# Final-norm weights broadcast on chip through the PE, with the last expert batch's down-projection loads split more finely and their waits rearranged

A Trainium2 kernel in raw Bass, reviewed for correctness before it was run.

## The reference

~~~python
import math
import jax, jax.numpy as jnp
from jax import lax
import numpy as np
D_MODEL = 1024
BATCH = 1
SEQ = 256
DEPTH = 1
N_META = 16
NORM_EPS = 1e-6
DA_HEADS = 8
DA_HEAD_DIM = 64
DA_V_DIM = 2 * DA_HEAD_DIM
DA_QK = DA_HEADS * 2 * DA_HEAD_DIM
DA_V = DA_HEADS * DA_V_DIM
Q_BLOCK = 128
ALIBI_SLOPES = tuple(2.0 ** (-8.0 * (h + 1) / DA_HEADS) for h in range(DA_HEADS))
DN_HEADS = 8
DN_HEAD_DIM = 128
DN_QK = DN_HEADS * DN_HEAD_DIM
DN_V = DN_HEADS * DN_HEAD_DIM
DN_CONV = 4
DN_CHUNK = 64
N_GROUPS = 4
EXPERTS_PER_GROUP = 8
N_EXPERTS = N_GROUPS * EXPERTS_PER_GROUP
D_EXPERT = 256
TOP_K = 2
IN_SIZES = (DA_QK, DA_QK, DA_V, DN_QK, DN_QK, DN_V, DN_V, DN_HEADS, DN_HEADS, D_MODEL, D_MODEL)
IN_OFFSETS = tuple(int(s) for s in np.cumsum(IN_SIZES)[:-1])
W_IN_COLS = int(sum(IN_SIZES))
kernel_name = "hybrid_diffattn_gdn_hmoe_block"
F32 = jnp.float32
def rms_norm(x, w):
    xf = x.astype(F32)
    y = xf * lax.rsqrt(jnp.mean(xf * xf, axis=-1, keepdims=True) + NORM_EPS)
    return (y * w.astype(F32)).astype(x.dtype)
def l2_normalize(x):
    return x * lax.rsqrt(jnp.sum(x * x, axis=-1, keepdims=True) + 1e-6)
def differential_attention(q, k, v, lq1, lk1, lq2, lk2, subln_w, lambda_init):
    B, L, _ = q.shape
    n_blk = -(-L // Q_BLOCK)
    Lp = n_blk * Q_BLOCK
    pad = ((0, 0), (0, Lp - L), (0, 0))
    qb = jnp.pad(q, pad).reshape(B, n_blk, Q_BLOCK, DA_HEADS, 2, DA_HEAD_DIM)
    qb = jnp.moveaxis(qb, 1, 0)
    kk = jnp.pad(k, pad).reshape(B, Lp, DA_HEADS, 2, DA_HEAD_DIM)
    vv = jnp.pad(v, pad).reshape(B, Lp, DA_HEADS, DA_V_DIM)
    lam = (jnp.exp(jnp.sum(lq1.astype(F32) * lk1.astype(F32)))
           - jnp.exp(jnp.sum(lq2.astype(F32) * lk2.astype(F32))) + lambda_init)
    slopes = jnp.asarray(ALIBI_SLOPES, dtype=F32)[:, None, None]
    k_pos = jnp.arange(Lp, dtype=jnp.int32)
    scale = DA_HEAD_DIM ** -0.5
    def attend_block(args):
        q_blk, start = args
        q_pos = start + jnp.arange(Q_BLOCK, dtype=jnp.int32)
        dist = (q_pos[:, None] - k_pos[None, :]).astype(F32)
        bias = jnp.where(dist >= 0, -slopes * dist, -jnp.inf)
        s = jnp.einsum('bqhmd,bkhmd->bhmqk', q_blk, kk, preferred_element_type=F32) * scale
        p = jax.nn.softmax(s + bias[None, :, None], axis=-1)
        w = p[:, :, 0] - lam * p[:, :, 1]
        return jnp.einsum('bhqk,bkhe->bqhe', w.astype(vv.dtype), vv, preferred_element_type=F32)
    starts = jnp.arange(n_blk, dtype=jnp.int32) * Q_BLOCK
    o = lax.map(attend_block, (qb, starts))
    o = jnp.moveaxis(o, 0, 1).reshape(B, Lp, DA_HEADS, DA_V_DIM)[:, :L]
    o = rms_norm(o, subln_w) * (1.0 - lambda_init)
    return o.reshape(B, L, DA_V).astype(v.dtype)
def chunk_gated_delta_rule(q, k, v, beta, g):
    B, Lc, H, _ = q.shape
    dv = v.shape[-1]
    C = DN_CHUNK
    N = Lc // C
    def to_chunks(t):
        return jnp.moveaxis(t.reshape((B, N, C, H) + t.shape[3:]), 3, 1)
    q, k, v, beta, g = (to_chunks(t) for t in (q, k, v, beta, g))
    gc = jnp.cumsum(g, axis=-1)
    incl = jnp.tril(jnp.ones((C, C), dtype=bool))
    strict = jnp.tril(jnp.ones((C, C), dtype=bool), -1)
    diff = gc[..., :, None] - gc[..., None, :]
    decay = jnp.where(incl, jnp.exp(jnp.where(incl, diff, 0.0)), 0.0)
    kb = k * beta[..., None]
    A = jnp.where(strict, jnp.einsum('bhnid,bhnjd->bhnij', kb, k) * decay, 0.0)
    eye = jnp.eye(C, dtype=F32)
    T = lax.linalg.triangular_solve(A + eye, jnp.broadcast_to(eye, A.shape),
                                    left_side=True, lower=True, unit_diagonal=True)
    u = jnp.einsum('bhnij,bhnje->bhnie', T, v * beta[..., None])
    w = jnp.einsum('bhnij,bhnjd->bhnid', T, kb * jnp.exp(gc)[..., None])
    qk = jnp.einsum('bhnid,bhnjd->bhnij', q, k) * decay
    q_dec = q * jnp.exp(gc)[..., None]
    k_dec = k * jnp.exp(gc[..., -1:] - gc)[..., None]
    g_tot = jnp.exp(gc[..., -1])
    xs = tuple(jnp.moveaxis(t, 2, 0) for t in (u, w, q_dec, k_dec, qk, g_tot))
    def step(S, inp):
        u_n, w_n, qd_n, kd_n, qk_n, gt_n = inp
        v_new = u_n - jnp.einsum('bhcd,bhde->bhce', w_n, S)
        o_n = jnp.einsum('bhcd,bhde->bhce', qd_n, S) + jnp.einsum('bhij,bhje->bhie', qk_n, v_new)
        S = S * gt_n[..., None, None] + jnp.einsum('bhcd,bhce->bhde', kd_n, v_new)
        return S, o_n
    S0 = jnp.zeros((B, H, q.shape[-1], dv), dtype=F32)
    _, o = lax.scan(step, S0, xs)
    o = jnp.moveaxis(o, 0, 2)
    return jnp.moveaxis(o, 1, 3).reshape(B, Lc, H, dv)
def gated_deltanet(q, k, v, gate, beta_logit, a_logit, conv_w, A_log, dt_bias, norm_w):
    B, L, _ = q.shape
    qkv = jnp.concatenate([q, k, v], axis=-1)
    ch = qkv.shape[-1]
    qkv = lax.conv_general_dilated(qkv, conv_w[:, None, :].astype(qkv.dtype), (1,), [(DN_CONV - 1, 0)],
                                   dimension_numbers=('NWC', 'WIO', 'NWC'), feature_group_count=ch)
    qkv = jax.nn.silu(qkv.astype(F32))
    qc, kc, vc = jnp.split(qkv, [DN_QK, 2 * DN_QK], axis=-1)
    qc = l2_normalize(qc.reshape(B, L, DN_HEADS, DN_HEAD_DIM)) * (DN_HEAD_DIM ** -0.5)
    kc = l2_normalize(kc.reshape(B, L, DN_HEADS, DN_HEAD_DIM))
    vc = vc.reshape(B, L, DN_HEADS, DN_HEAD_DIM)
    beta = jax.nn.sigmoid(beta_logit.astype(F32))
    g = -jnp.exp(A_log.astype(F32)) * jax.nn.softplus(a_logit.astype(F32) + dt_bias.astype(F32))
    front = (-N_META) % DN_CHUNK
    total = front + L
    back = (-total) % DN_CHUNK
    def pad(t):
        return jnp.pad(t, ((0, 0), (front, back)) + ((0, 0),) * (t.ndim - 2))
    o = chunk_gated_delta_rule(pad(qc), pad(kc), pad(vc), pad(beta), pad(g))[:, front:front + L]
    o = rms_norm(o, norm_w) * jax.nn.silu(gate.astype(F32).reshape(B, L, DN_HEADS, DN_HEAD_DIM))
    return o.reshape(B, L, DN_V).astype(gate.dtype)
def hierarchical_moe(x, wg_r, bg_r, we_r, be_r, w_gate, w_up, w_down):
    B, L, D = x.shape
    xt = x.reshape(B * L, D)
    g_prob = jax.nn.softmax((xt @ wg_r).astype(F32) + bg_r.astype(F32), axis=-1)
    g_w, g_i = lax.top_k(g_prob, 1)
    e_logit = ((xt @ we_r).astype(F32) + be_r.astype(F32)).reshape(-1, N_GROUPS, EXPERTS_PER_GROUP)
    e_logit = jnp.einsum('tg,tge->te', jax.nn.one_hot(g_i[:, 0], N_GROUPS, dtype=F32), e_logit)
    e_prob = jax.nn.softmax(e_logit, axis=-1)
    e_w, e_i = lax.top_k(e_prob, TOP_K)
    e_w = e_w / jnp.sum(e_w, axis=-1, keepdims=True)
    weights = g_w * e_w
    expert_ids = g_i * EXPERTS_PER_GROUP + e_i
    combine = jnp.sum(jax.nn.one_hot(expert_ids, N_EXPERTS, dtype=F32) * weights[..., None], axis=1)
    y = jnp.zeros((B * L, D), dtype=F32)
    for e in range(N_EXPERTS):
        h = jax.nn.silu(xt @ w_gate[e]) * (xt @ w_up[e])
        y = y + combine[:, e:e + 1] * (h @ w_down[e]).astype(F32)
    return y.reshape(B, L, D).astype(x.dtype)
def setup_inputs(seed: int = 0) -> dict:
    key = jax.random.key(seed)
    ks = jax.random.split(key, 26)
    nrm = jax.random.normal
    Ld = DEPTH
    dt = jnp.exp(jax.random.uniform(ks[11], (Ld, DN_HEADS)) * (math.log(0.1) - math.log(0.001)) + math.log(0.001))
    return {
        "x": nrm(ks[0], (BATCH, SEQ, D_MODEL), F32),
        "meta_tokens": nrm(ks[1], (N_META, D_MODEL), F32),
        "norm1_w": 1.0 + 0.02 * nrm(ks[2], (Ld, D_MODEL), F32),
        "w_in": nrm(ks[3], (Ld, D_MODEL, W_IN_COLS), F32) * D_MODEL ** -0.5,
        "lambda_q1": 0.1 * nrm(ks[4], (Ld, DA_HEAD_DIM), F32),
        "lambda_k1": 0.1 * nrm(ks[5], (Ld, DA_HEAD_DIM), F32),
        "lambda_q2": 0.1 * nrm(ks[6], (Ld, DA_HEAD_DIM), F32),
        "lambda_k2": 0.1 * nrm(ks[7], (Ld, DA_HEAD_DIM), F32),
        "da_subln_w": 1.0 + 0.02 * nrm(ks[8], (Ld, DA_V_DIM), F32),
        "dn_conv_w": nrm(ks[9], (Ld, DN_CONV, 2 * DN_QK + DN_V), F32) * DN_CONV ** -0.5,
        "dn_A_log": jnp.log(jax.random.uniform(ks[10], (Ld, DN_HEADS), F32, 1.0, 16.0)),
        "dn_dt_bias": dt + jnp.log(-jnp.expm1(-dt)),
        "dn_norm_w": 1.0 + 0.02 * nrm(ks[12], (Ld, DN_HEAD_DIM), F32),
        "w_branch_attn": nrm(ks[13], (Ld, DA_V, D_MODEL), F32) * DA_V ** -0.5,
        "w_branch_dn": nrm(ks[14], (Ld, DN_V, D_MODEL), F32) * DN_V ** -0.5,
        "w_out": nrm(ks[15], (Ld, D_MODEL, D_MODEL), F32) * D_MODEL ** -0.5,
        "norm2_w": 1.0 + 0.02 * nrm(ks[16], (Ld, D_MODEL), F32),
        "router_group_w": nrm(ks[17], (Ld, D_MODEL, N_GROUPS), F32) * D_MODEL ** -0.5,
        "router_group_b": 0.01 * nrm(ks[18], (Ld, N_GROUPS), F32),
        "router_expert_w": nrm(ks[19], (Ld, D_MODEL, N_EXPERTS), F32) * D_MODEL ** -0.5,
        "router_expert_b": 0.01 * nrm(ks[20], (Ld, N_EXPERTS), F32),
        "expert_w_gate": nrm(ks[21], (Ld, N_EXPERTS, D_MODEL, D_EXPERT), F32) * D_MODEL ** -0.5,
        "expert_w_up": nrm(ks[22], (Ld, N_EXPERTS, D_MODEL, D_EXPERT), F32) * D_MODEL ** -0.5,
        "expert_w_down": nrm(ks[23], (Ld, N_EXPERTS, D_EXPERT, D_MODEL), F32) * D_EXPERT ** -0.5,
        "final_norm_w": 1.0 + 0.02 * nrm(ks[24], (D_MODEL,), F32),
    }
def reference(x, meta_tokens, norm1_w, w_in, lambda_q1, lambda_k1, lambda_q2, lambda_k2, da_subln_w,
              dn_conv_w, dn_A_log, dn_dt_bias, dn_norm_w, w_branch_attn, w_branch_dn, w_out, norm2_w,
              router_group_w, router_group_b, router_expert_w, router_expert_b,
              expert_w_gate, expert_w_up, expert_w_down, final_norm_w):
    B = x.shape[0]
    meta = jnp.broadcast_to(meta_tokens[None].astype(x.dtype), (B, N_META, D_MODEL))
    h = jnp.concatenate([meta, x], axis=1)
    for layer in range(DEPTH):
        lambda_init = 0.8 - 0.6 * math.exp(-0.3 * layer)
        u = rms_norm(h, norm1_w[layer])
        proj = jnp.einsum('bld,dn->bln', u, w_in[layer])
        (a_q, a_k, a_v, d_q, d_k, d_v, d_gate, d_beta, d_a, gate_a, gate_d) = jnp.split(proj, IN_OFFSETS, axis=-1)
        y_a = differential_attention(a_q, a_k, a_v, lambda_q1[layer], lambda_k1[layer], lambda_q2[layer],
                                     lambda_k2[layer], da_subln_w[layer], lambda_init)
        y_d = gated_deltanet(d_q, d_k, d_v, d_gate, d_beta, d_a, dn_conv_w[layer], dn_A_log[layer],
                             dn_dt_bias[layer], dn_norm_w[layer])
        y_a = jnp.einsum('ble,ed->bld', y_a, w_branch_attn[layer])
        y_d = jnp.einsum('ble,ed->bld', y_d, w_branch_dn[layer])
        mixed = jax.nn.sigmoid(gate_a) * y_a + jax.nn.sigmoid(gate_d) * y_d
        h = h + jnp.einsum('bld,de->ble', mixed, w_out[layer])
        h = h + hierarchical_moe(rms_norm(h, norm2_w[layer]), router_group_w[layer], router_group_b[layer],
                                 router_expert_w[layer], router_expert_b[layer], expert_w_gate[layer],
                                 expert_w_up[layer], expert_w_down[layer])
    h = rms_norm(h, final_norm_w)
    return h[:, N_META:]
_drawn_inputs = setup_inputs
def setup_inputs(seed=0):
    import zlib
    import numpy as np
    out = dict(_drawn_inputs(seed))
    spreads = {}
    factors = {'router_group_b': 2.936,
     'router_expert_b': 4.521,
     'final_norm_w': 8.165,
     'da_subln_w': 3.626,
     'dn_norm_w': 5.31,
     'norm2_w': 3.045}
    for name, (base, spread) in spreads.items():
        noise = np.random.default_rng([zlib.crc32(name.encode()), seed]).standard_normal(out[name].shape)
        drawn = base * np.exp(spread * noise) if base else spread * noise
        out[name] = __import__('jax').numpy.asarray(drawn.astype(out[name].dtype))
    for name, factor in factors.items():
        out[name] = (out[name] * factor).astype(out[name].dtype)
    return out
~~~

## The kernel before

This version passed the check below.

Parts that the change does not touch are left out, as marked.

~~~python
from contextlib import ExitStack
import math
import concourse.bass as bass
from concourse import mybir
P = 128
D = 1024
NC = D // P
Q = P // 2
META = 16
SEQ = 256
L = META + SEQ
TT = SEQ // P
H = 8
SCALE = 64 ** -0.5
LAMBDA_INIT = 0.8 - 0.6 * math.exp(-0.3 * 0)
EPS = 1e-6
NEG = -1e30
CONV = 4
N_GROUPS, PER_GROUP, N_EXPERTS, D_EXPERT = 4, 8, 32, 256
EPB = 4
N_BATCH = N_EXPERTS // EPB
CAP = P // EPB
UNIT = 2048
SLOTS = 12
TWINS = (0, 1, 2, 3, 4, 5, 6, 8, 9, 10, 11)
NSS = 3 * H
# ... lines 27 to 29 left out
ALU = mybir.AluOpType
ACT = mybir.ActivationFunctionType
AX = mybir.AxisListType.X
W_COL = dict(aq=0, ak=1024, av=2048, dq=3072, dk=4096, dv=5120, gate=6144, ga=7184, gb=8208)
BA_COL = 7168
KINDS = ["ak", "av", "aq", "dq", "dk", "dv", "gate", "ga", "ya", "gb", "yd", "out"]
TILES = [(kind, j) for kind in KINDS for j in range(8)]
FIRST = {kind: 8 * i for i, kind in enumerate(KINDS)}
SPLIT = [n for n, (kind, _) in enumerate(TILES) if kind != "out"]
AHEAD = 2
NSPLIT = AHEAD + 2
LONG_LEAD = range(FIRST["aq"], FIRST["gate"] + 6)
SPLITS_AT = [[n + AHEAD] if n < LONG_LEAD.start or n >= LONG_LEAD.stop else [n + AHEAD + 1] for n in range(len(SPLIT))]
SPLITS_AT[LONG_LEAD.start].insert(0, LONG_LEAD.start + AHEAD)
SPLITS_AT[LONG_LEAD.stop] = []
FIVE_UNTIL = LONG_LEAD.stop + AHEAD
HI_OF = []
# ... lines 47 to 49 left out
TSLOTS = 6
YA_SLOT, FREE = TSLOTS + 4, TSLOTS + 3
OUT_HI = (YA_SLOT, TSLOTS + 2, TSLOTS, TSLOTS + 1)
N_UNITS = len(TILES) // 2
V_NORM1, V_SUBLN, V_DNW, V_NORM2, V_CONV = 0, 8, 9, 10, 18
N_VEC = V_CONV + CONV * 3 * H
def hybrid_block(nc, x, meta_tokens, norm1_w, w_in, lambda_q1, lambda_k1, lambda_q2, lambda_k2, da_subln_w,
# ... lines 57 to 59 left out
    with ExitStack() as ctx:
        def sem(name):
            return ctx.enter_context(nc.semaphore(name))
        FLOATS = 53100
        base = -(-nc.sbuf_base // 64) * 64
        arena = nc.alloc_sbuf_tensor_at("arena", [P, FLOATS], F32, offset=base)
        bank = [ctx.enter_context(nc.psum_tensor(f"bank{i}", [P, 512], F32)) for i in range(8)]
# ... lines 67 to 91 left out
        S = at(spare + 4 * SEQ, H, P)
        NCOL = 2 * H + 1
        ident, ones, strict = (new(P) for _ in range(3))
        shapes = top[0]
        tri, causal_add = new(P), new(P)
# ... lines 97 to 108 left out
        lam_in, lam = new(4, 64), new(8)
        blog, alog, dtb, eA, beta, g, sp, tmp17 = (new(NCOL) for _ in range(8))
        gc2 = new(2, NCOL)
        egc, nbegc, kdec, egt, ngc, nbeta = (new(NCOL) for _ in range(6))
        ba_meta = new(16)
        rsum, rinv, nmax = (new(2, 2) for _ in range(3))
        pick, pickw = at(shapes_end, TT, EPB, CAP), at(shapes_end + TT * P, TT, EPB, CAP)
        sil = at(shapes_end + 2 * TT * P, D_EXPERT)
        assert shapes_end + 2 * TT * P + D_EXPERT <= top[0]
        slot_no = new(CAP)
        keep4, keep32 = new(TT, 4), new(TT, 32)
        const = new(4)
        c_eps, c_one, c_q = (const[:, i:i + 1] for i in range(3))
        vec = new(P)
        ssq, rstd = new(4), new(4)
        top[0] = -(-top[0] // 8) * 8
        uT_start = top[0]
        new(2 * NC, L)
        uT_hi, uT_lo = rounded("uT_hi", uT_start, NC, L), rounded("uT_lo", uT_start + NC * L, NC, L)
        dqk_start = top[0]
        dqT, dkT = new(H, L), new(H, L)
        dv_start = top[0]
        dv_tok, dvT_meta, dkT_meta = new(TT, H, P), new(H, META), new(H, META)
        yaT_start = top[0]
        ya_lo = rounded("ya_lo", yaT_start, H, SEQ)
        yaT = new(H, SEQ)
        top[0] = -(-top[0] // 8) * 8
        zone = top[0]
        aqT, akT, v_tok = new(H, SEQ), new(H, L), new(TT, H, P)
        v_meta = at(spare, H, P)
        NPREP = 3
# ... lines 140 to 147 left out
        NACC = 3
# ... lines 149 to 159 left out
        NB = 8
# ... lines 161 to 258 left out
        def split_source(eng, q):
            u, half = divmod(SPLIT[q], 2)
            eng.wait_ge(slot_in[u % TSLOTS], 16 * (u // TSLOTS + 1))
            return unit(u)[:, :, half * P:(half + 1) * P]
        def low_of(n):
# ... lines 264 to 285 left out
        def down_in(e, odd):
            return down_twin[e] if odd and NC + e in TWINS else ring[:, NC + e, :]
        def down_of(e, odd):
            return down_in(e, odd).rearrange("p (c n) -> p c n", c=2)
        ARRIVAL = (2, 0, 1)
        TOKENS = [slice(META + t * P, META + (t + 1) * P) for t in range(TT)] + [slice(0, META)]
        BY_DVE = ("ya", "yd", "out")
# ... lines 293 to 296 left out
        ATT_UNITS = H * TT
        SLOTS_A = 24 + 2
        UNIT_SLOT = [i - 7 for i in range(7)] + [2 * i for i in range(ATT_UNITS - 7)]
        FIRST_SLOT = UNIT_SLOT[0]
        TURN_SLOT = [m + (2 if i < 7 else 3) for i, m in enumerate(UNIT_SLOT)]
        OUT_SLOT = [m + 1 for m in TURN_SLOT]
# ... lines 303 to 313 left out
        TR = []
# ... lines 315 to 321 left out
        TR_NO = {k: i for i, k in enumerate(TR)}
        STEPS = ["s0", "s1", "s2", "s3", "s4", "s5", "s6", "s7", "t1", "x2", "t2", "x3", "t3", "v", "o", "q"]
        META_STEPS = ["s0", "s1", "s2", "s3", "s4", "s5", "s6", "s7", "w", "m"]
        GROUPS = [[("meta", 0, s)] for s in META_STEPS]
# ... lines 326 to 330 left out
        DN = [k for group in GROUPS for k in group]
        SIGNALS = {
# ... lines 333 to 339 left out
        NOT_META, NOT_CHUNK, NOT_LAST = ("p", "grow", "x1", "q_scaled", "off"), ("bv",), ("kd", "state")
# ... lines 341 to 355 left out
        RESULTS = [[(every, every, slice(0, SEQ - P)), (every, first_half, slice(SEQ - P, SEQ))],
                   [(every, rest, slice(SEQ - P, SEQ))]]
        AFTER = 4
        filler = list(range(FIRST["dq"] + SLOTS_A, FIRST["yd"] - AFTER))
        after = list(range(FIRST["yd"] - AFTER, FIRST["yd"]))
        MIX_ORDER = []
        BEHIND_GROUP = {"s0": 3, "t2": 2}
# ... lines 363 to 371 left out
        BEHIND = []
# ... lines 373 to 398 left out
        def _(sp):
            sp.dma_start(xin[0:META, 2, :], meta_tokens).then_inc(x_in[2], 16)
            def load_unit(first_expert, odd, s):
                signal = (twin_in if odd and s in TWINS else slot_in)[s]
                if s < NC:
                    e, m = divmod(s, 2)
                    src, dst = (w_gate_e, w_up_e)[m], gate_up_in(s, odd)
                else:
                    e = s - NC
                    src, dst = w_down_r, down_in(e, odd)
                sp.dma_start(dst, src[:, bass.ds(first_expert + e, 1), :].rearrange("p a x -> p (a x)")).then_inc(signal, 16)
            for t in range(TT):
                sp.dma_start(xin[:, t, :], x[0, t * P:(t + 1) * P, :]).then_inc(x_in[t], 16)
            for u in range(N_UNITS):
# ... lines 413 to 416 left out
                c0 = (0 if kind in branch_v else W_COL[kind]) + j * P
                sp.dma_start(unit(u), src[:, :, c0:c0 + 2 * P]).then_inc(slot_in[u % TSLOTS], 16)
                if u == TSLOTS - 1:
                    for i, v in enumerate((lambda_q1, lambda_k1, lambda_q2, lambda_k2)):
# ... lines 421 to 424 left out
                if u == FIVE_UNTIL // 2 + 6:
                    sp.wait_ge(oss_ready, 2)
                    sp.wait_ge(css_ready, H + 1)
                    load_unit(0, False, FREE)
                if u == N_UNITS - 3:
                    sp.wait_ge(tile_ready, FIRST["gb"] + 8)
                    for twin in (4, 5):
                        load_unit(EPB, True, twin)
                    for t in range(TT):
                        sp.dma_start(h_tok[:, t, :], x[0, t * P:(t + 1) * P, :]).then_inc(h_in, 16)
            load_unit(EPB, True, NC)
            sp.wait_ge(yd_lo_ready, 2)
            load_unit(EPB, True, NC - 2)
            sp.wait_ge(gate_ready, 3 * H)
            load_unit(0, False, SLOTS - 1)
            def wait_tiles(s):
                if s < TSLOTS:
# ... lines 442 to 445 left out
            for s in range(TSLOTS):
                if s not in out_slots:
                    wait_tiles(s)
                    load_unit(0, False, s)
            sp.wait_ge(mixed, 2 * NC)
            for s in (0, 1):
                load_unit(EPB, True, s)
            for i, s in enumerate(out_slots):
                wait_tiles(s)
                load_unit(0, False, s)
                wait_tiles(OUT_HI[i])
                load_unit(0, False, OUT_HI[i])
            sp.wait_ge(tile_ready, len(TILES))
            for s in (2, 3, NC + 2):
                load_unit(EPB, True, s)
            sp.wait_ge(gathered, 1)
            sp.wait_ge(u2_ready, TT)
            load_unit(EPB, True, NC + 1)
            sp.wait_ge(comb_ready, 1)
            load_unit(EPB, True, NC + 3)
            sp.wait_ge(gate_used, 1)
            for s in range(0, NC, 2):
                load_unit(2 * EPB, False, s)
            sp.wait_ge(up_used, 1)
            load_unit(EPB, True, NC - 1)
            for s in range(1, NC - 1, 2):
                load_unit(2 * EPB, False, s)
            def load_batch(first_expert, odd, used):
                sp.wait_ge(up_used, used + 1)
                for s in range(NC - 1, SLOTS):
                    load_unit(first_expert, odd, s)
                for s in range(NC - 1):
                    load_unit(first_expert + EPB, not odd, s)
            def load_last(first_expert):
                sp.wait_ge(up_used, N_BATCH - 1)
                load_unit(first_expert, True, NC - 1)
                sp.dma_start(fnorm_b, final_norm_w.unsqueeze(0).broadcast_to([P, D])).then_inc(h_in, 16)
                load_unit(first_expert, True, NC)
                for half in range(2):
                    cols = slice(half * 512, (half + 1) * 512)
                    for e in range(1, EPB):
                        sp.dma_start(down_of(e, True)[:, :, cols],
                                     w_down_c[:, first_expert + e, :, cols]).then_inc(last_in if half else twin_in[NC + e], 16)
            with sp.Fori(1, N_BATCH // 2 - 1) as pair:
                load_batch(2 * pair * EPB, False, 2 * pair - 1)
                load_batch((2 * pair + 1) * EPB, True, 2 * pair)
            load_batch((N_BATCH - 2) * EPB, False, N_BATCH - 3)
            load_last((N_BATCH - 1) * EPB)
            sp.wait_ge(ov_flag, 1)
            beyond = sp.value_load(ovi[0:1, 0:1], min_val=0, max_val=2 * SEQ)
            with sp.If(beyond > 0):
                with sp.Fori(0, N_EXPERTS) as e:
                    sp.wait_ge(combined, N_BATCH)
                    sp.wait_ge(f_y, e * 4 + 1)
                    sp.dma_start(ring[:, 0, :], w_gate_e[:, bass.ds(e, 1), :].rearrange("p a x -> p (a x)")).then_inc(f_in, 16)
                    sp.dma_start(ring[:, 1, :], w_up_e[:, bass.ds(e, 1), :].rearrange("p a x -> p (a x)")).then_inc(f_in, 16)
                    sp.dma_start(f_down, w_down_e[:, bass.ds(e, 1), :, :].rearrange("p a c f -> p (a c) f")).then_inc(f_in, 16)
            for t in range(TT):
# ... lines 504 to 509 left out
        def _(pool):
# ... lines 511 to 515 left out
            def select(o, i, pattern, op, fill, base, mult):
                return pool.affine_select(out=o, in_=i, pattern=pattern, compare_op=op, fill=fill,
                                          base=base, channel_multiplier=mult)
            link(pool.memset(ones, 1.0))
            select(ident, ones, [[-1, P]], ALU.is_equal, 0.0, 0, 1).then_inc(ident_ready, 1)
            pool.memset(c_eps, EPS)
            pool.memset(one_of, 0.0)
# ... lines 523 to 526 left out
            link(pool.memset(causal_add, 0.0))
            select(tri, ones, [[1, P]], ALU.is_ge, 0.0, 0, -1)
            select(strict, ones, [[1, P]], ALU.is_gt, 0.0, 0, -1)
            link(select(causal_add, causal_add, [[1, P]], ALU.is_ge, NEG, 0, -1))
            def blocks(dst, src, size, fill=0.0):
# ... lines 532 to 534 left out
                link(select(v, v, [[size, P // size], [0, size]], ALU.is_ge, fill, size - 1, -1))
            blocks(block16, ones, META)
            blocks(tri16, tri, META)
            blocks(causal_add16, causal_add, META, NEG)
            for q in range(2):
                rows, cols = slice(q * Q, (q + 1) * Q), slice(q * Q, (q + 1) * Q)
                pool.tensor_copy(ident_c[rows, :], ident[rows, cols])
                link(pool.tensor_copy(block16_c[rows, :], block16[rows, cols]))
                link(pool.memset(off32_c[rows, :], 0.0))
                for b in range(2):
                    half = slice(q * Q + 32 * b, q * Q + 32 * b + 32)
                    link(pool.memset(off32_c[half, 32 * b:32 * b + 32], 1.0))
                link(pool.tensor_scalar(off64_c[rows, :], off32_c[rows, :], -1.0, 1.0, ALU.mult, ALU.add))
                link(pool.tensor_tensor(off32_c[rows, :], off32_c[rows, :], block16_c[rows, :], ALU.subtract))
            link(pool.tensor_copy(own_head, block16.rearrange("p (b s) -> p b s", s=META)[:, :, 0]))
            pool.tensor_copy(spread16[0:META, :].rearrange("p (b s) -> p b s", s=META),
                             ident[0:META, 0:META].unsqueeze(1).broadcast_to([META, H, META]))
            pool.wait_ge(xn_ready, 3)
            pool.iota(slot_no.bitcast(I32), [[1, CAP]], base=0, channel_multiplier=0)
# ... lines 554 to 627 left out
        def _(pe):
            pe.wait_ge(ident_ready, 1)
            def keep_clock(ps, times, src=ident):
                for _ in range(times):
                    pe.matmul(ps[:, 0:P], ident, src, start=True, stop=True)
            keep_clock(bank[1], 10)
            for i, t in enumerate(ARRIVAL):
# ... lines 635 to 640 left out
                if t == 0:
                    pe.wait_ge(vec_in, 16 * 5)
                    pe.transpose(bank[0][:, 0:N_VEC], vec_rows[0:N_VEC, :], ident[0:N_VEC, 0:N_VEC]).then_inc(vec_T, 1)
                keep_clock(bank[1], (2, 13, 5)[t])
            def ba_logit_products():
# ... lines 646 to 652 left out
            def tile(n, chunks=range(NC)):
# ... lines 654 to 658 left out
                if chunks[0] == 0:
                    if n in SPLIT:
                        wait_split(pe, q)
                    else:
                        pe.wait_ge(slot_in[u % TSLOTS], 16 * (u // TSLOTS + 1))
                    if n >= 2:
                        wait_tile_out(pe, n - 2)
# ... lines 666 to 771 left out
            def key_sums(m):
# ... lines 773 to 782 left out
                elif m == 11 + H:
                    pe.wait_ge(csq_ready, H + 1)
                    k = 3 * P + 2 * H
                    pe.matmul(bank[4][:, k:k + 1], ksq_meta, ones[:, 0:1], start=True, stop=True).then_inc(css_ready, 1)
            def att_ss(b):
                pe.wait_ge(osq_ready, 4 * (b + 1))
# ... lines 789 to 818 left out
            def dn(t, c, s):
                w = work[c]
                X, Y, Z = (bank[2 + 3 * c + i][:, :].rearrange("p (h i) -> p h i", h=4) for i in range(3))
# ... lines 822 to 852 left out
                T, TT_, X_ = small(c, 6, 0), small(c, 5, 1), small(c, 5, 0)
# ... lines 854 to 984 left out
            def piece_seed(t, i):
                return pe.matmul(bank[2 * t + i // 2][:, (i % 2) * 256:(i % 2 + 1) * 256], ident,
                                 h_tok[:, t, i * 256:(i + 1) * 256], start=(i % 2 == 0), stop=False, skip_group_check=True)
            for n in range(FIRST["out"], len(TILES)):
                tile(n)
                j = n - FIRST["out"]
                if j >= 2 and j % 2 == 0:
                    piece_turn(j // 2 - 1)
                if j >= 3 and j % 2 == 1:
                    if j < 7:
                        piece_logits(j // 2 - 1)
# ... lines 996 to 1001 left out
            for i in range(1, 4):
                last = piece_seed(0, i)
            last.then_inc(gathered, 1)
            keep_clock(bank[4], 12)
            pe.wait_ge(assigned, 1)
            pe.matmul(bank[7][:, 0:32], strict, asg[:, 0, :], start=True, stop=True)
            pe.matmul(bank[7][:, 32:64], ones, asg[:, 0, :], start=True, stop=False)
            pe.matmul(bank[7][:, 32:64], strict, asg[:, 1, :], start=False, stop=True).then_inc(ranked, 1)
            keep_clock(bank[4], 5)
            pe.wait_ge(u2_ready, TT)
            def wait_weights(pair, odd, s):
                before = 16 * (N_UNITS // TSLOTS) if s < TSLOTS else 0
                if s not in TWINS:
                    pe.wait_ge(slot_in[s], (2 * pair + odd) * 16 + before + 16)
                elif odd:
                    pe.wait_ge(twin_in[s], pair * 16 + 16)
                else:
                    pe.wait_ge(slot_in[s], pair * 16 + before + 16)
            def combine_part(b, half, t):
                pe.wait_ge(down_d if half else down_a, b + 1)
                last = pe.matmul(bank[2 * t + half][:, :], pickT[:, t, :], dsb[:, half * 512:(half + 1) * 512],
                                 start=False, stop=False, skip_group_check=True)
                last.then_inc(combined if half and t == TT - 1 else half_sum, 1)
            def batch(pair, odd, first=False, last_one=False):
                b = 2 * pair + odd
                pe.wait_ge(pick_made, b + 1)
                for group in range(2):
                    for c in range(4 * group, 4 * group + 4):
                        for t in range(TT):
                            last = pe.matmul(bank[6 + group][:, (c % 4) * P:(c % 4 + 1) * P], u2[:, t, c * P:(c + 1) * P],
                                             pick[:, t].rearrange("p e s -> p (e s)"), start=(t == 0), stop=(t == TT - 1))
                    last.then_inc(gathered, 1)
                    if first and group == 0:
                        pe.wait_ge(routed, 1)
                        pe.matmul(bank[5][:, 0:TT * 32], ones, eq.rearrange("p t k -> p (t k)"), start=True, stop=True).then_inc(ov_sum, 1)
                if last_one:
                    for _ in range(16):
                        pe.matmul(bank[5][:, 0:P], ident, ident, start=True, stop=True)
                pe.wait_ge(xg_a, b + 1)
                for m, used in enumerate((gate_used, up_used)):
                    for s in range(m, NC, 2):
                        wait_weights(pair, odd, s)
                    for c in range(NC):
                        if m == 0 and c == 4:
                            pe.wait_ge(xg_d, b + 1)
                        for e in range(EPB):
                            last = pe.matmul(bank[4 + 2 * m][CAP * e:CAP * (e + 1), 0:D_EXPERT],
                                             xg[:, c, CAP * e:CAP * (e + 1)], gate_up(2 * e + m, odd)[:, c],
                                             start=(c == 0), stop=(c == NC - 1), tile_position=(0, CAP * e))
                    last.then_inc(used, 1)
                    if m == 0:
                        pe.wait_ge(picked, b + 1)
                        pe.wait_ge(ov_flag, 1)
                        for t in range(TT):
                            last = pe.transpose(bank[5][:, t * P:(t + 1) * P], pickw[:, t].rearrange("p e s -> p (e s)"), ident)
                        last.then_inc(gathered, 1)
                pe.wait_ge(hid_ready, b + 1)
                for fc in range(2):
                    last = pe.transpose(bank[5][:, (2 + fc) * P:(3 + fc) * P], hid.rearrange("p (q c) -> p c q", c=2)[:, fc], ident)
                last.then_inc(hidT_ps, 1)
                pe.wait_ge(hidT_ready, b + 1)
                for e in range(EPB):
                    wait_weights(pair, odd, NC + e)
                for half in range(2):
                    if last_one and half:
                        combine_part(b, 0, 0)
                        pe.wait_ge(last_in, 16 * (EPB - 1))
                    for fc in range(2):
                        for e in range(EPB):
                            last = pe.matmul(bank[6 + half][CAP * e:CAP * (e + 1), :], hidT[:, fc, CAP * e:CAP * (e + 1)],
                                             down_of(e, odd)[:, fc, half * 512:(half + 1) * 512], start=(fc == 0), stop=(fc == 1),
                                             tile_position=(0, CAP * e))
                    last.then_inc(down_used, 1)
                if last_one:
                    for half, t in ((0, 1), (1, 0), (1, 1)):
                        combine_part(b, half, t)
                    return
                for half in range(2):
                    pe.wait_ge(down_a if half == 0 else down_d, b + 1)
                    for t in range(TT):
                        last = pe.matmul(bank[2 * t + half][:, :], pickT[:, t, :], dsb[:, half * 512:(half + 1) * 512],
                                         start=False, stop=False, skip_group_check=True)
                last.then_inc(combined, 1)
            batch(0, 0, first=True)
            batch(0, 1)
            with pe.Fori(1, N_BATCH // 2 - 1) as pair:
                for odd in range(2):
                    batch(pair, odd)
            batch(N_BATCH // 2 - 1, 0)
            batch(N_BATCH // 2 - 1, 1, last_one=True)
            beyond = pe.value_load(ovi[0:1, 0:1], min_val=0, max_val=2 * SEQ)
            with pe.If(beyond > 0):
                for s in (f_y, f_hT, f_sum):
                    pe.sem_inc(s, 1)
                for t in range(TT):
                    for c in range(NC):
                        last = pe.transpose(bank[4 + 2 * t + c // 4][:, (c % 4) * P:(c % 4 + 1) * P],
                                            u2[:, t, c * P:(c + 1) * P], ident)
                last.then_inc(f_u2T_ps, 1)
                pe.wait_ge(f_u2T, 1)
                with pe.Fori(0, N_EXPERTS) as e:
                    pe.wait_ge(f_in, e * 48 + 48)
                    for fc in range(2):
                        pe.wait_ge(f_hT, e * 2 + fc + 1)
                        for k in range(2):
                            for c in range(NC):
                                last = pe.matmul(bank[4][:, k * SEQ:(k + 1) * SEQ], unit(k)[:, c, fc * P:(fc + 1) * P], u2T_all[:, c, :],
                                                 start=(c == 0), stop=(c == NC - 1))
                        last.then_inc(f_h, 1)
                    pe.wait_ge(f_hT, e * 2 + 3)
                    for t in range(TT):
                        for half in range(2):
                            k = 2 * t + half
                            for fc in range(2):
                                last = pe.matmul(bank[5][:, :], fhT[:, fc, t * P:(t + 1) * P], f_down[:, fc, half * 512:(half + 1) * 512],
                                                 start=(fc == 0), stop=(fc == 1))
                            last.then_inc(f_y, 1)
                            pe.wait_ge(f_acc, e * 4 + k + 1)
                            last = pe.matmul(bank[k][:, :], ident, dsb[:, 0:512], start=False, stop=False, skip_group_check=True)
                            last.then_inc(f_sum, 1)
        @block.scalar
        def _(act):
# ... lines 1124 to 1303 left out
            def dn(t, c, s):
                w = work[c]
                X, Y, Z = (bank[2 + 3 * c + i][:, :].rearrange("p (h i) -> p h i", h=4) for i in range(3))
# ... lines 1307 to 1381 left out
            def out_high(i):
                u = FIRST["out"] // 2 + i
                act.wait_ge(slot_in[u % TSLOTS], 16 * (u // TSLOTS + 1))
                users = [n for n in SPLIT if HI_OF[n] < NSPLIT and HI_OF[n] // 2 == OUT_HI[i] - TSLOTS]
                act.wait_ge(tile_ready, users[-1] + 1 if users else FIRST["yd"])
# ... lines 1387 to 1426 left out
            def batch(b):
                act.wait_ge(gathered, b * 3 + 2)
                for c in range(4):
                    last = act.activation(xg[:, c, :], bank[6][:, c * P:(c + 1) * P], ACT.Copy, scale=norm2_pc[:, c:c + 1])
# ... lines 1431 to 1439 left out
            with act.If(beyond > 0):
                with act.Fori(0, N_EXPERTS) as e:
                    for fc in range(2):
                        act.wait_ge(f_h, e * 2 + fc + 1)
                        act.activation(ftmp, bank[4][:, 0:SEQ], ACT.Tanh, scale=0.5).then_inc(f_sig, 1)
                act.wait_ge(f_sum, N_EXPERTS * 4 + 1)
# ... lines 1446 to 1455 left out
            for t in range(TT):
                if t:
                    act.wait_ge(combined, N_BATCH)
                    link(squares(t, 1))
                act.wait_ge(var3_ready, 1)
# ... lines 1461 to 1466 left out
        def _(dve):
# ... lines 1468 to 1628 left out
            def tile_out(n):
# ... lines 1630 to 1647 left out
                else:
                    if j == 0:
                        dve.wait_ge(h_in, 16 * TT)
                    piece = h_tok[:, j % 2, (j // 2) * 256:(j // 2 + 1) * 256]
                    last = tt(piece, ps, piece, ALU.add)
# ... lines 1653 to 1678 left out
            def dn(t, c, s):
                w = work[c]
                n = 1 if t == "meta" else 4
                X, Y, Z = (bank[2 + 3 * c + i][:, :].rearrange("p (h i) -> p h i", h=4)[:, 0:n, :] for i in range(3))
# ... lines 1683 to 1689 left out
                T = piece(6, 0)
# ... lines 1691 to 1799 left out
            def piece_out(i):
                dve.wait_ge(hT_ps, i + 1)
                tt(u2T[:, 2 * i:2 * i + 2, :], bank[4 + i % 2][:, :].rearrange("p (c i) -> p c i", c=2),
                   vec[:, V_NORM2 + 2 * i:V_NORM2 + 2 * i + 2].unsqueeze(2).broadcast_to([P, 2, SEQ]), ALU.mult).then_inc(hT_ready, 1)
            def mix_low(j):
                dve.wait_ge(mix_hi_ready, j + 1)
# ... lines 1806 to 1817 left out
            for n in range(FIRST["out"], len(TILES)):
# ... lines 1819 to 1821 left out
                j = n - FIRST["out"]
                if j >= 2 and j % 2 == 0:
                    piece_out(j // 2 - 1)
            piece_out(3)
# ... lines 1826 to 1830 left out
            dve.wait_ge(logits_ready, 1)
            wide = lambda v, n: v.unsqueeze(2).broadcast_to([P, TT, n])
            sc_ = lambda i: sc[:, i, :]
            for t in range(TT):
# ... lines 1835 to 1845 left out
            for t in range(TT):
                last = tt(me[:, t, :].rearrange("p (g e) -> p g e", g=4), lg[:, t, 4:36].rearrange("p (g e) -> p g e", g=4),
                          pen[:, t, :].unsqueeze(2).broadcast_to([P, 4, PER_GROUP]), ALU.add)
            mark(last)
            follow()
# ... lines 1851 to 1864 left out
            dve.wait_ge(rank_ready, 1)
            def make_pick(b):
                dve.wait_ge(gathered, b * 3 + 1)
                for t in range(TT):
                    last = tt(pick[:, t], slot_no.unsqueeze(1).broadcast_to([P, EPB, CAP]),
                              rank[:, t, bass.ds(b * EPB, EPB)].unsqueeze(2).broadcast_to([P, EPB, CAP]), ALU.is_equal)
                last.then_inc(pick_made, 1)
                dve.wait_ge(pick_made, b + 1)
            def routing_weights():
                dve.wait_ge(r_exp, 1)
                link(dve.tensor_reduce(sc_(5), gd, AX, ALU.add))
                link(dve.reciprocal(sc_(5), sc_(5)))
                dve.wait_ge(r_exp, 2)
                link(ts(sc_(6), sc_(4), 1.0, None, ALU.add))
                link(dve.reciprocal(sc_(6), sc_(6)))
                link(tt(sc_(6), sc_(6), sc_(5), ALU.mult))
                link(tt(sc_(7), sc_(6), sc_(4), ALU.mult))
                mark(tt(e1, e1, wide(sc_(6), 32), ALU.mult))
                link(tt(e2, e2, wide(sc_(7), 32), ALU.mult))
                tt(comb, e1, e2, ALU.add).then_inc(comb_ready, 1)
                dve.wait_ge(comb_ready, 1)
            def after_pick(b):
                for t in range(TT):
                    last = tt(pickw[:, t], pick[:, t],
                              comb[:, t, bass.ds(b * EPB, EPB)].unsqueeze(2).broadcast_to([P, EPB, CAP]), ALU.mult)
                last.then_inc(picked, 1)
                dve.wait_ge(gathered, b * 3 + 3)
                tt(xg[:, 4:8, :], bank[7][:, :].rearrange("p (c i) -> p c i", i=P),
                   norm2_pc[:, 4:8].unsqueeze(2).broadcast_to([P, 4, P]), ALU.mult).then_inc(xg_d, 1)
                dve.wait_ge(gathered, b * 3 + 4)
                dve.tensor_copy(pickT, bank[5][:, 0:2 * P].rearrange("p (t i) -> p t i", t=TT))
                dve.wait_ge(g_sig, b + 1)
                stt(sil, sil, 1.0, bank[4][:, 0:D_EXPERT], ALU.add, ALU.mult).then_inc(hid_step, 1)
                dve.wait_ge(hid_step, b + 1)
                dve.wait_ge(up_used, b + 1)
                stt(hid, sil, 0.5, bank[6][:, 0:D_EXPERT], ALU.mult, ALU.mult).then_inc(hid_ready, 1)
                dve.wait_ge(hidT_ps, b + 1)
                dve.tensor_copy(hidT, bank[5][:, 2 * P:4 * P].rearrange("p (t i) -> p t i", t=2)).then_inc(hidT_ready, 1)
                dve.wait_ge(down_used, 2 * b + 2)
                dve.tensor_copy(dsb[:, 512:D], bank[7][:, :]).then_inc(down_d, 1)
            make_pick(0)
            routing_weights()
            after_pick(0)
            with dve.Fori(1, N_BATCH) as b:
                make_pick(b)
                after_pick(b)
            beyond = dve.value_load(ovi[0:1, 0:1], min_val=0, max_val=2 * SEQ)
            with dve.If(beyond > 0):
                dve.wait_ge(ovf_ready, 1)
                dve.wait_ge(f_u2T_ps, 1)
                for t in range(TT):
                    for k in range(2):
                        last = tt(u2T_all[:, 4 * k:4 * k + 4, t * P:(t + 1) * P], bank[4 + 2 * t + k][:, :].rearrange("p (c i) -> p c i", i=P),
                                  norm2_pc[:, 4 * k:4 * k + 4].unsqueeze(2).broadcast_to([P, 4, P]), ALU.mult)
                last.then_inc(f_u2T, 1)
                with dve.Fori(0, N_EXPERTS) as e:
                    for fc in range(2):
                        dve.wait_ge(f_sig, e * 2 + fc + 1)
                        stt(ftmp, ftmp, 1.0, bank[4][:, 0:SEQ], ALU.add, ALU.mult).then_inc(f_step, 1)
                        dve.wait_ge(f_step, e * 2 + fc + 1)
                        stt(fhT[:, fc, :], ftmp, 0.5, bank[4][:, SEQ:2 * SEQ], ALU.mult, ALU.mult).then_inc(f_hT, 1)
                    for t in range(TT):
                        for half in range(2):
                            k = 2 * t + half
                            dve.wait_ge(f_y, e * 4 + k + 2)
                            dve.wait_ge(f_sum, e * 4 + k + 1)
                            dve.tensor_scalar(dsb[:, 0:512], bank[5][:, :], ovf[:, t, bass.ds(e, 1)], None, ALU.mult).then_inc(f_acc, 1)
                dve.wait_ge(f_sum, N_EXPERTS * 4 + 1)
            cols = [slice(half * 512, (half + 1) * 512) for half in range(2)]
            def weigh(t, half):
                return tt(result[:, t, cols[half]], bank[2 * t + half][:, :], fnorm_b[:, cols[half]], ALU.mult)
            dve.wait_ge(ssq3_ready, 1)
            dve.wait_ge(h_in, 16 * (TT + 1))
            mark(weigh(0, 0))
            dve.wait_ge(ssq3_ready, 2)
            weigh(1, 0).then_inc(weighted, 1)
            ts(ssq[:, 0:TT], sc[:, 8, :], 1.0 / D, EPS, ALU.mult, ALU.add).then_inc(var3_ready, 1)
            dve.wait_ge(ssq3_ready, TT + 1)
            mark(weigh(0, 1))
            follow()
            dve.wait_ge(rstd3_ready, 1)
            ts(result[:, 0, :], result[:, 0, :], rstd[:, 0:1], None, ALU.mult).then_inc(out_ready, 1)
            dve.wait_ge(rstd3_ready, 2)
            stt(result[:, 1, cols[1]], bank[3][:, :], rstd[:, 1:2], fnorm_b[:, cols[1]], ALU.mult, ALU.mult).then_inc(out_ready, 1)
_INS = ['x', 'meta_tokens', 'norm1_w', 'w_in', 'lambda_q1', 'lambda_k1', 'lambda_q2', 'lambda_k2', 'da_subln_w',
        'dn_conv_w', 'dn_A_log', 'dn_dt_bias', 'dn_norm_w', 'w_branch_attn', 'w_branch_dn', 'w_out', 'norm2_w',
        'router_group_w', 'router_group_b', 'router_expert_w', 'router_expert_b', 'expert_w_gate', 'expert_w_up',
        'expert_w_down', 'final_norm_w']
_OUTS = [((1, SEQ, D), 'float32')]
def kernel(**inputs):
    import numpy as _np
    import concourse.bacc as _bacc
    from concourse import mybir as _mybir
    from concourse.bass_utils import run_bass_kernel_spmd as _run
    nc = _bacc.Bacc("TRN2", target_bir_lowering=False, num_devices=1)
    arrays, args = {}, []
    for name in _INS:
        a = _np.ascontiguousarray(inputs[name])
        arrays[f"in_{name}_dram"] = a
        args.append(nc.dram_tensor(f"in_{name}_dram", a.shape, _mybir.dt.from_np(a.dtype), kind="ExternalInput").ap())
    for i, (shape, dtype) in enumerate(_OUTS):
        dt = _mybir.dt.from_np(_np.dtype(dtype))
        args.append(nc.dram_tensor(f"out_{i}_dram", shape, dt, kind="ExternalOutput").ap())
# ... lines 1968 to 1972 left out
~~~

## The change

The 512 KiB broadcast DMA of `final_norm_w` is taken out of the tail of the weight stream. A [128, 8] tile `fnorm_pc` is loaded early instead, VectorE spreads it over a diagonal in `fnorm_b`, and a matmul with `ones` replicates it to all partitions through banks 4 and 5 while the last batch waits for weights. The second column half of the last three down projections is then loaded one row chunk `fc` at a time, so that the PE can start on the first chunk before the last bytes have landed.

~~~diff
--- before.py
+++ after.py
@@ -120,8 +120,9 @@
         const = new(4)
         c_eps, c_one, c_q = (const[:, i:i + 1] for i in range(3))
         vec = new(P)
         ssq, rstd = new(4), new(4)
+        fnorm_pc = new(NC)
         top[0] = -(-top[0] // 8) * 8
         uT_start = top[0]
         new(2 * NC, L)
         uT_hi, uT_lo = rounded("uT_hi", uT_start, NC, L), rounded("uT_lo", uT_start + NC * L, NC, L)
@@ -462,8 +463,9 @@
             sp.wait_ge(u2_ready, TT)
             load_unit(EPB, True, NC + 1)
             sp.wait_ge(comb_ready, 1)
             load_unit(EPB, True, NC + 3)
+            sp.dma_start(fnorm_pc, final_norm_w.rearrange("(p c) -> p c", c=NC)).then_inc(h_in, 16)
             sp.wait_ge(gate_used, 1)
             for s in range(0, NC, 2):
                 load_unit(2 * EPB, False, s)
             sp.wait_ge(up_used, 1)
@@ -478,15 +480,14 @@
                     load_unit(first_expert + EPB, not odd, s)
             def load_last(first_expert):
                 sp.wait_ge(up_used, N_BATCH - 1)
                 load_unit(first_expert, True, NC - 1)
-                sp.dma_start(fnorm_b, final_norm_w.unsqueeze(0).broadcast_to([P, D])).then_inc(h_in, 16)
                 load_unit(first_expert, True, NC)
-                for half in range(2):
-                    cols = slice(half * 512, (half + 1) * 512)
+                for e in range(1, EPB):
+                    sp.dma_start(down_of(e, True)[:, :, 0:512], w_down_c[:, first_expert + e, :, 0:512]).then_inc(twin_in[NC + e], 16)
+                for fc in range(2):
                     for e in range(1, EPB):
-                        sp.dma_start(down_of(e, True)[:, :, cols],
-                                     w_down_c[:, first_expert + e, :, cols]).then_inc(last_in if half else twin_in[NC + e], 16)
+                        sp.dma_start(down_of(e, True)[:, fc, 512:D], w_down_c[:, first_expert + e, fc, 512:D]).then_inc(last_in if fc else slot_in[NC + e], 16)
             with sp.Fori(1, N_BATCH // 2 - 1) as pair:
                 load_batch(2 * pair * EPB, False, 2 * pair - 1)
                 load_batch((2 * pair + 1) * EPB, True, 2 * pair)
             load_batch((N_BATCH - 2) * EPB, False, N_BATCH - 3)
@@ -1034,14 +1035,20 @@
                     if first and group == 0:
                         pe.wait_ge(routed, 1)
                         pe.matmul(bank[5][:, 0:TT * 32], ones, eq.rearrange("p t k -> p (t k)"), start=True, stop=True).then_inc(ov_sum, 1)
                 if last_one:
-                    for _ in range(16):
+                    for _ in range(8):
                         pe.matmul(bank[5][:, 0:P], ident, ident, start=True, stop=True)
+                    pe.wait_ge(pick_made, N_BATCH + 1)
+                    for half in range(2):
+                        last = pe.matmul(bank[4 + half][:, :], ones, fnorm_b[:, half * 512:(half + 1) * 512], start=True, stop=True)
+                    last.then_inc(gathered, 1)
                 pe.wait_ge(xg_a, b + 1)
                 for m, used in enumerate((gate_used, up_used)):
                     for s in range(m, NC, 2):
                         wait_weights(pair, odd, s)
+                    if last_one and m == 0:
+                        pe.wait_ge(xg_d, N_BATCH)
                     for c in range(NC):
                         if m == 0 and c == 4:
                             pe.wait_ge(xg_d, b + 1)
                         for e in range(EPB):
@@ -1062,12 +1069,16 @@
                 pe.wait_ge(hidT_ready, b + 1)
                 for e in range(EPB):
                     wait_weights(pair, odd, NC + e)
                 for half in range(2):
-                    if last_one and half:
-                        combine_part(b, 0, 0)
-                        pe.wait_ge(last_in, 16 * (EPB - 1))
                     for fc in range(2):
+                        if last_one and half:
+                            if fc:
+                                combine_part(b, 0, 0)
+                                pe.wait_ge(last_in, 16 * (EPB - 1))
+                            else:
+                                for e in range(1, EPB):
+                                    pe.wait_ge(slot_in[NC + e], 16 * (N_BATCH // 2) + 16)
                         for e in range(EPB):
                             last = pe.matmul(bank[6 + half][CAP * e:CAP * (e + 1), :], hidT[:, fc, CAP * e:CAP * (e + 1)],
                                              down_of(e, odd)[:, fc, half * 512:(half + 1) * 512], start=(fc == 0), stop=(fc == 1),
                                              tile_position=(0, CAP * e))
@@ -1882,17 +1893,21 @@
                 mark(tt(e1, e1, wide(sc_(6), 32), ALU.mult))
                 link(tt(e2, e2, wide(sc_(7), 32), ALU.mult))
                 tt(comb, e1, e2, ALU.add).then_inc(comb_ready, 1)
                 dve.wait_ge(comb_ready, 1)
-            def after_pick(b):
+            def after_pick(b, last_one=False):
                 for t in range(TT):
                     last = tt(pickw[:, t], pick[:, t],
                               comb[:, t, bass.ds(b * EPB, EPB)].unsqueeze(2).broadcast_to([P, EPB, CAP]), ALU.mult)
                 last.then_inc(picked, 1)
                 dve.wait_ge(gathered, b * 3 + 3)
+                if last_one:
+                    dve.wait_ge(gathered, b * 3 + 4)
+                    for half in range(2):
+                        dve.tensor_copy(fnorm_b[:, half * 512:(half + 1) * 512], bank[4 + half][:, :])
                 tt(xg[:, 4:8, :], bank[7][:, :].rearrange("p (c i) -> p c i", i=P),
                    norm2_pc[:, 4:8].unsqueeze(2).broadcast_to([P, 4, P]), ALU.mult).then_inc(xg_d, 1)
-                dve.wait_ge(gathered, b * 3 + 4)
+                dve.wait_ge(gathered, b * 3 + 4 + last_one)
                 dve.tensor_copy(pickT, bank[5][:, 0:2 * P].rearrange("p (t i) -> p t i", t=TT))
                 dve.wait_ge(g_sig, b + 1)
                 stt(sil, sil, 1.0, bank[4][:, 0:D_EXPERT], ALU.add, ALU.mult).then_inc(hid_step, 1)
                 dve.wait_ge(hid_step, b + 1)
@@ -1904,12 +1919,18 @@
                 dve.tensor_copy(dsb[:, 512:D], bank[7][:, :]).then_inc(down_d, 1)
             make_pick(0)
             routing_weights()
             after_pick(0)
-            with dve.Fori(1, N_BATCH) as b:
+            with dve.Fori(1, N_BATCH - 1) as b:
                 make_pick(b)
                 after_pick(b)
+            make_pick(N_BATCH - 1)
+            dve.wait_ge(h_in, 16 * (TT + 1))
+            dve.wait_ge(up_used, N_BATCH - 1)
+            tt(fnorm_b.rearrange("p (i c) -> p i c", c=NC), ident.unsqueeze(2).broadcast_to([P, P, NC]),
+               fnorm_pc.unsqueeze(1).broadcast_to([P, P, NC]), ALU.mult).then_inc(pick_made, 1)
             beyond = dve.value_load(ovi[0:1, 0:1], min_val=0, max_val=2 * SEQ)
+            after_pick(N_BATCH - 1, True)
             with dve.If(beyond > 0):
                 dve.wait_ge(ovf_ready, 1)
                 dve.wait_ge(f_u2T_ps, 1)
                 for t in range(TT):
@@ -1933,9 +1954,9 @@
             cols = [slice(half * 512, (half + 1) * 512) for half in range(2)]
             def weigh(t, half):
                 return tt(result[:, t, cols[half]], bank[2 * t + half][:, :], fnorm_b[:, cols[half]], ALU.mult)
             dve.wait_ge(ssq3_ready, 1)
-            dve.wait_ge(h_in, 16 * (TT + 1))
+            dve.wait_ge(xg_d, N_BATCH)
             mark(weigh(0, 0))
             dve.wait_ge(ssq3_ready, 2)
             weigh(1, 0).then_inc(weighted, 1)
             ts(ssq[:, 0:TT], sc[:, 8, :], 1.0 / D, EPS, ALU.mult, ALU.add).then_inc(var3_ready, 1)
~~~

## The check

The check is the build for the chip, then a run in the instruction-level simulator with its race detector on. The run must end, and the outputs must be finite and agree with the reference within bounds. The ways it can end:

A. it passes
B. a data race: two accesses to the same memory (SBUF, PSUM or DRAM) that nothing orders, a PSUM bank conflict among them
C. a semaphore race: a wait that different increments can meet, or an increment or clear that is not ordered with a wait and can change what the wait sees
D. deadlock or hang: instructions wait on each other for ever, whether the build finds the cycle, the simulator stops, or the run times out
E. NaN or inf turns up in an output or on the way
F. wrong values: finite, but they differ from the reference by more than the check allows
G. a read of memory that was never written or still holds another tile's data, or an access out of bounds
H. the build refuses the kernel: no space, an operand or instruction that the hardware rules do not allow, or a check of the builder such as low-precision accumulation
I. the chip stops the program with an error

## The review, before the run

**Broadcast arithmetic.** `fnorm_pc[p, c]` holds `final_norm_w[8p + c]`. The diagonal puts `ident[p, i] * fnorm_pc[p, c]` at column 8i + c. Summing over partitions with `ones` gives `final_norm_w[col]` on every partition, plus exact zeros. All 1024 columns are written before the matmul reads them. Each matmul output is 512 fp32, one bank.

**`fnorm_b`.** Its storage was already free after `up_used` 7, which the old DMA relied on. VectorE now quotes the same bound, `dve.wait_ge(up_used, N_BATCH - 1)`.
- The diagonal reaches the PE through `pick_made` 9.
- The copy back waits for `gathered` 25, which follows both matmuls.
- `weigh` waits for `xg_d` 8, which is signalled after both copies.

All three are safe.

**`gathered`.** It stands at 1 + 3·7 = 22 when batch 7 starts. The two gather groups give 23 and 24, the new matmuls 25, the pickT transposes 26. VectorE waits for 24, 25 and `b * 3 + 4 + last_one` = 26. ScalarE's 23 is unchanged.

**`pick_made`, `h_in`.** The ninth `pick_made` increment follows VectorE's own wait for 8. The `fnorm_pc` load is issued after `comb_ready`, later than VectorE's `h_in` wait for 32, so 48 is unambiguous.

**Banks 4 and 5.** Batch 6's readers finished before `pick_made` 9. The last batch's gate matmuls into bank 4, and the later transposes into bank 5, follow `pe.wait_ge(xg_d, N_BATCH)`, so they cannot meet the copies. There is no cycle: VectorE needs the `fnorm_pc` load, `up_used` 7, gather results and the new matmuls to raise `xg_d`, and none of these waits for `xg_d` 8.

**Early `value_load` of `ovi`.** The PE waited for `ov_flag` before batch 0's transposes, and VectorE waited for those through `gathered`. This is ordered.

**Down loads.** The slices `[:, fc, 512:D]` match on both sides at [128, 512]. The destinations are `down_twin`, last read in batch 5. Moving `combine_part(b, 0, 0)` between the two `fc` passes touches bank 0 with `start=False`, so bank 7's open groups keep their bits.

**`slot_in[9..11]`: least trust.** The new first-chunk loads signal `slot_in[NC + e]`, and the PE waits for `16 * (N_BATCH // 2) + 16` = 80. The total is right: batches 0, 2, 4 and 6 give 64, and the new load makes 80. The ordering is not.

Batch 6's own slots 9 to 11 are issued after `up_used` 6 and take the count from 48 to 64. The PE waits for that 64 in `wait_weights(pair, odd, NC + e)`. That wait comes after batch 6's `up_used` increment, after `hid_ready` and after `hidT_ready`.

`load_last` waits only for `up_used` 7 before it issues the new DMAs. Nothing makes the PE pass its wait for 64 first, and nothing shows SP that batch 6's down loads have landed, since `up_used` 7 depends only on slots 0 to 7.

Two DMAs can therefore be outstanding on one semaphore with a wait at the value between them. For example, 48 + 8 of the old load + 8 of the new reaches 64 with half of that slot's batch 6 down weights missing. The Trainium skill's page "DMA: Bandwidth & Descriptors" describes this case: engines finish independently, the same queue does not order completions, and each transfer in flight needs its own semaphore.

Earlier reloads avoided this. An even down slot was reloaded two batches later, after its wait, and the old tail used `twin_in`, whose last wait was in batch 5, and the separate `last_in`. Separate destinations remove the memory hazard but not the semaphore one. The only escape is a detector that treats one queue's DMAs as completing in order.

**Space.** `new(NC)` adds eight floats to an arena of 53100. The top of the allocation is not shown, so a small risk remains.

Chances: A 17%, B 3%, C 73%, D 1%, E 0.5%, F 2%, G 0.5%, H 3%, I 0%.

Forecast: C

## The result

The version failed with a semaphore race.

~~~text
SemaphoreRace: SP (I-389) increments semaphore 118:slot_in9 from 64 to 80 and is not ordered after PE (I-5245)'s wait for it >= 64, which can be met by SP (I-373) (incremented it to 64) and also by this update: on hardware the wait may pass after either.
~~~

## The repair

A later version passed the same check. Against the failing version:

~~~diff
--- before.py
+++ after.py
@@ -478,18 +478,19 @@
                     load_unit(first_expert, odd, s)
                 for s in range(NC - 1):
                     load_unit(first_expert + EPB, not odd, s)
             def load_last(first_expert):
                 sp.wait_ge(up_used, N_BATCH - 1)
                 load_unit(first_expert, True, NC - 1)
                 load_unit(first_expert, True, NC)
                 for e in range(1, EPB):
                     sp.dma_start(down_of(e, True)[:, :, 0:512], w_down_c[:, first_expert + e, :, 0:512]).then_inc(twin_in[NC + e], 16)
+                sp.wait_ge(down_used, 2 * (N_BATCH - 1))
                 for fc in range(2):
                     for e in range(1, EPB):
                         sp.dma_start(down_of(e, True)[:, fc, 512:D], w_down_c[:, first_expert + e, fc, 512:D]).then_inc(last_in if fc else slot_in[NC + e], 16)
             with sp.Fori(1, N_BATCH // 2 - 1) as pair:
                 load_batch(2 * pair * EPB, False, 2 * pair - 1)
                 load_batch((2 * pair + 1) * EPB, True, 2 * pair)
             load_batch((N_BATCH - 2) * EPB, False, N_BATCH - 3)
             load_last((N_BATCH - 1) * EPB)
             sp.wait_ge(ov_flag, 1)
~~~

## Why

**The lines.** The change makes `load_last` signal a semaphore that the weight stream already uses: `.then_inc(last_in if fc else slot_in[NC + e], 16)`. For `e` = 1 to 3 and `fc` = 0, that is `slot_in[9]`, `slot_in[10]` and `slot_in[11]`. The version before used `twin_in[NC + e]` and `last_in` there.

**The count on slot 9.**
- Slot 9 is in `TWINS`, so `load_unit` signals `slot_in[9]` for even batches only. Batch 0 loads it as `FREE`, which gives 16.
- The `Fori` trips with `pair` 1 and 2 load it for batches 2 and 4, which gives 48.
- `load_batch((N_BATCH - 2) * EPB, False, N_BATCH - 3)` loads batch 6 and gives 64.
- The new load gives 80.

On the PE, batch 6 is `batch(N_BATCH // 2 - 1, 0)`. There `wait_weights(pair, odd, NC + e)` asks for `pair * 16 + before + 16` = 3·16 + 0 + 16 = 64. These are the tool's numbers: the PE waits for 64, I-373 made it 64, and I-389 makes it 80.

The instruction numbers agree. After the slot 9 load of batch 6 come slots 10 and 11, slots 0 to 6 of batch 7, one wait, slots 7 and 8, and three column halves. That is 15 instructions, so the new slot 9 load is the sixteenth, 373 + 16 = 389.

**The missing order.** SP reaches the new load after `sp.wait_ge(up_used, N_BATCH - 1)`, which is 7. In batch 6 the PE raises `up_used` to 7, then waits for `hid_ready` and `hidT_ready`, and only then for 64. So 7 does not mean that the wait for 64 has passed. It does not mean that batch 6's slot 9 has landed either, because the gate and up products read slots 0 to 7 only. Both DMAs may be in flight, and increments from either can carry the count to 64.

The other two signals are sound. The last earlier wait on `twin_in[9]` is batch 5's, for 48, and `up_used` 7 puts the PE past it. `last_in` has one wait, for the full 48.

**The repair.** It is one line, `sp.wait_ge(down_used, 2 * (N_BATCH - 1))`, placed before the loop that signals `slot_in`. Each batch raises `down_used` twice, after its down products, so 14 needs both halves of batch 6. Those matmuls follow the PE's waits for 64 on slots 9 to 11. Once SP passes 14, every earlier load on these semaphores has landed and every wait for 64 is over.

This is a cure, because it adds the order that was missing, and one line serves all three semaphores. It closes no cycle: batch 6's products need nothing that is issued behind the new wait. The `twin_in` loads stay ahead of the wait, so only the second column half is held back.

The repair diff alters nothing else. The diagonal, the `ones` matmuls, the copies from banks 4 and 5 and the extra `gathered` and `pick_made` counts passed unaltered, so they have nothing to do with the fault.

**Not settled.** The tool names only slot 9. Slots 10 and 11 have the same counts by reading, but no message was shown for them. A separate semaphore for the `fc` = 0 loads should also remove the race without stalling SP; this was not run. What the new wait costs in time is not shown.

## On a chip

It can do harm in principle: the Trainium skill's page "DMA: Bandwidth & Descriptors" says that the engines of one DMA finish independently and that a second DMA on the same semaphore can fill the count, with stale data seen on trn2, so batch 6's down products could read old weights. By the code 14 other loads are issued between the two on slot 9, so some DMA engine would have to run that far ahead of another. Nothing shown says whether that happens.

## The review in hindsight

The review was right. The deciding step was not to stop at the total of 80 but to ask what keeps the new increment away from the earlier wait: "Nothing makes the PE pass its wait for 64 first". It got there by placing the wait in PE program order, after `up_used`, `hid_ready` and `hidT_ready`, and by noting that, of batch 6's loads, `up_used` 7 depends only on slots 0 to 7.

It also kept the memory question apart from the semaphore question. The destinations are different buffers, which pointed to C rather than B.

Its example, 48 + 8 + 8, is valid arithmetic, but the review did not say that 14 other loads are issued between the two DMAs. The example shows that the order is missing, not that such a skew is likely.

## What to carry to other kernels

When a load is moved onto a semaphore that already counts other loads, checking that the final total is right is not enough. For every earlier wait on that semaphore, find the line that makes the issuing engine know, before it issues the next increment, that the wait has passed or that the loads it counts have landed. A signal raised earlier in the same batch than the wait proves nothing about it. Look for a wait on something that the waiter signals after that wait, or for a semaphore of the load's own, even when the destinations differ; whether the memory itself is ordered is a separate check.
